# A change to a kernel

A Trainium2 kernel in raw Bass for eight cores. Each change is traced through the code before it is run; then its result is given, and at the end why.

## The inputs

From the reference program:

~~~python
D_MODEL = 1024
BATCH = 1
SEQ = 512
DEPTH = 2
N_MIXERS = 2
HEAD_DIM = 64
N_HEADS = D_MODEL // HEAD_DIM
DILATED_GROUPS = ((128, 1), (512, 4), (2048, 16))
N_GROUPS = len(DILATED_GROUPS)
ROPE_THETA = 500000.0
ROPE_DIM = HEAD_DIM // 4
BLK = 64
CONV_WIDTH = 3
FFN_HIDDEN = -(-8 * D_MODEL // (3 * 256)) * 256
NORM_EPS = 1e-6
NEG_INF = -1e30
kernel_name = "hybrid_dilated_attn_shortconv_adaln_encoder"
_drawn_inputs = setup_inputs
def setup_inputs(seed: int = 0) -> dict:
    key = jax.random.key(seed)
    ks = jax.random.split(key, 16)
    D, F = D_MODEL, FFN_HIDDEN
    n_a = (DEPTH + N_MIXERS - 1) // N_MIXERS
    n_b = DEPTH // N_MIXERS
    nrm = lambda k, shape, fan: jax.random.normal(k, shape, jnp.float32) * (fan ** -0.5)
    return {
        "x": jax.random.normal(ks[0], (BATCH, SEQ, D), jnp.float32),
        "c": jax.random.normal(ks[1], (BATCH, D), jnp.float32),
        "attn_w_qkv": nrm(ks[2], (n_a, D, N_GROUPS * 3 * D), D),
        "attn_w_o": nrm(ks[3], (n_a, D, D), D),
        "conv_w_in": nrm(ks[4], (n_b, D, 3 * D), D),
        "conv_w": nrm(ks[5], (n_b, CONV_WIDTH, D), CONV_WIDTH),
        "conv_w_out": nrm(ks[6], (n_b, D, D), D),
        "ada_w": nrm(ks[7], (DEPTH, D, 6 * D), D),
        "ada_b": 0.02 * jax.random.normal(ks[8], (DEPTH, 6 * D), jnp.float32),
        "norm_mix_g": 1.0 + 0.02 * jax.random.normal(ks[9], (DEPTH, D), jnp.float32),
        "norm_ffn_g": 1.0 + 0.02 * jax.random.normal(ks[10], (DEPTH, D), jnp.float32),
        "ffn_w_in": nrm(ks[11], (DEPTH, D, 2 * F), D),
        "ffn_w_out": nrm(ks[12], (DEPTH, F, D), F),
        "final_g": 1.0 + 0.02 * jax.random.normal(ks[13], (D,), jnp.float32),
    }
def setup_inputs(seed=0):
    import zlib
    import numpy as np
    out = dict(_drawn_inputs(seed))
    spreads = {}
    factors = {'norm_ffn_g': 2.885, 'norm_mix_g': 3.16, 'final_g': 2.779}
    for name, (base, spread) in spreads.items():
        noise = np.random.default_rng([zlib.crc32(name.encode()), seed]).standard_normal(out[name].shape)
        drawn = base * np.exp(spread * noise) if base else spread * noise
        out[name] = __import__('jax').numpy.asarray(drawn.astype(out[name].dtype))
    for name, factor in factors.items():
        out[name] = (out[name] * factor).astype(out[name].dtype)
    return out
~~~

## The kernel

This version passes the check below. Parts that the changes do not touch are left out, as marked.

~~~python
from contextlib import ExitStack
import numpy as np
import concourse.bass as bass
from concourse import mybir
F32 = mybir.dt.float32
F32R = mybir.dt.float32r
ALU = mybir.AluOpType
ACT = mybir.ActivationFunctionType
AXIS = mybir.AxisListType
P = 128
CORES = 8
D = 1024
S = 512
KT = D // P
F = 2816
FT = F // P
DH = 64
HEADS = D // DH
GROUPS = 3
EPS = 1e-6
SCALE = DH ** -0.5
NEG = -1e30
OWN = S // CORES
T = OWN + 2
REACH = 64
DILATION = (1, 4, 16)
GROUP_ORDER = (1, 2, 0)
CLASSES = 4
PER = S // CLASSES
ROWS = P // CLASSES
FROM, NQ = 16, 17
TQ = CLASSES * NQ
W0 = CLASSES * 49
CHUNK0 = W0 // 2
LEFT = CLASSES * FROM + 1
NEAR = W0 // CLASSES
AS = slice(FROM, FROM + NQ)
KLEN = {1: S, 2: S, 0: W0}
KCOL = {1: 0, 2: S, 0: 2 * S}
KEYS = 2 * S + W0
SCOL = {1: 0, 2: PER, 0: 2 * PER}
SCORES = 2 * PER + W0
QUARTERS = 4
QF = D // QUARTERS
SLAB = KT * QF
HALF = D // 2
QHEADS = HEADS // QUARTERS
RING, MORE = 7, 13
HI = 2
ARING = 5
HEAD_SLOTS = (2, 3, 4, 5)
JOBS = 12
FIRST_JOBS = 2
JOB_VEC = (1, 0, 2, 3, 4, 5, 7, 6, 8, 9, 10, 11)
QUERIES = (("Q", 1), ("Q", 2), ("Q", 0))
VALUE_SLABS = (("V", 1), ("V", 2))
QUARTER_SLABS = (*QUERIES, ("K", 0), ("V", 0), ("K", 1), ("K", 2))
QUARTER_SLABS_LAST = (*QUERIES, ("K", 1), ("K", 0), ("K", 2))
TILES = (*(("Q", g, 0) for _, g in QUERIES), ("K", 0, 0), ("K", 0, 1), ("V", 0, 0),
         *(("K", g, part) for g in (1, 2) for part in (0, 1)))
TILES_LAST = (*(("Q", g, 0) for _, g in QUERIES), *(("K", g, part) for part in (0, 1) for g in (1, 0, 2)), ("V", 0, 0))
NT = len(TILES)
def qkv_stream():
    order = []
    for q in range(QUARTERS):
        last = q == QUARTERS - 1
        order += [(what, g, q) for what, g in (QUARTER_SLABS_LAST if last else QUARTER_SLABS)]
        if q:
            order += [(what, g, q - 1) for what, g in VALUE_SLABS]
        if last:
            order += [(what, g, q) for what, g in (("V", 0), *VALUE_SLABS)]
    return order
STREAM = qkv_stream()
SLAB_OF = {slab: n for n, slab in enumerate(STREAM)}
QKV_SLABS = len(STREAM)
ALL_TILES = TILES * (QUARTERS - 1) + TILES_LAST
QKV_TILES = len(ALL_TILES)
WO = QKV_SLABS
PAIRS = FT // 2
FFN_IN0 = WO + QUARTERS
FFN_OUT0 = FFN_IN0 + FT
CONV_IN = FFN_OUT0 + PAIRS
CONV_OUT = CONV_IN + 3 * QUARTERS
FFN_IN1 = CONV_OUT + QUARTERS
FFN_OUT1 = FFN_IN1 + FT
SLABS = FFN_OUT1 + PAIRS
SPLIT_SLABS = (("K", 1), ("K", 2))
SPLITS = [n for n in range(QKV_SLABS) if STREAM[n][:2] in SPLIT_SLABS]
SPLIT_NO = {n: i for i, n in enumerate(SPLITS)}
COLUMN_BANKS = 4
DOWN_BANK = 4
NORM_BANK = 6
SBANK, PTBANK, XBANK, OBANK, QBANK = 2, 4, 5, 7, 7
YBANKS = (4, 5, 6)
SH1, SC1, G1, SH2, SC2, G2 = (KT * n for n in range(6))
L1 = 6 * KT
GATES = (G1, G2, L1 + G1, L1 + G2)
SHIFTS = (SH2, L1 + SH1, L1 + SH2)
SCALES = (SC1, SC2, L1 + SC1, L1 + SC2)
ALL_T, OWN_T = slice(0, T), slice(1, OWN + 1)
COLS = (ALL_T, ALL_T, OWN_T, OWN_T)
GROUPS_OF = (QUARTERS, 2, QUARTERS, 2)
BEFORE = (0, 4, 6, 10)
SLOT_CHUNKS = ((0, 0, 1, 1, 1, 1, 2, 2, 3, 2), *((1, 0, 1, 1, 1, 2, 4, 3, 4, 3),) * 2, (1, 0, 1, 3, 2, 3, 3, 2, 4, 0),
               (0, 3, 3, 0, 2))
CHUNKS = [divmod(c, KT) for c in range(JOBS * KT)]
CHUNK_SLOT = [slot for slot, n in enumerate(sum(SLOT_CHUNKS, ())) for _ in range(n)]
CHUNK_LEAD = 4
HEAD_CHUNKS = FIRST_JOBS * KT
SLAB_0_AFTER = HEAD_CHUNKS - 4
assert len(CHUNK_SLOT) + HEAD_CHUNKS == len(CHUNKS)
def tile_slab(j):
    what, g, _ = ALL_TILES[j]
    return SLAB_OF[what, g, j // NT]
def last_tile(n):
    if n >= QKV_SLABS:
        return QKV_TILES + n - QKV_SLABS + 1
    return max(j for j in range(QKV_TILES) if tile_slab(j) == n) + 1
def chunk_buffers():
    slots, before, uses, last, count = [], [], [], {}, {}
    for c in range(JOBS * KT):
        slot = c % (ARING + 2 * len(HEAD_SLOTS)) if c < HEAD_CHUNKS else (c - HEAD_CHUNKS) % ARING
        slots.append(slot)
        before.append(last.get(slot))
        last[slot] = c
        count[slot] = count.get(slot, 0) + 1
        uses.append(count[slot])
    return slots, before, uses
ADA_SLOT, ADA_BEFORE, ADA_USE = chunk_buffers()
def head_chunks(slot):
    own = [ARING + 2 * HEAD_SLOTS.index(slot) + i for i in range(2)]
    return max(c for c in range(HEAD_CHUNKS) if ADA_SLOT[c] in own) + 1
def mix_steps():
    steps = []
    for q in range(QUARTERS - 1):
        steps += [(q, slice(0, 4), k, slice(2 * rp, 2 * rp + 2)) for k in range(KT) for rp in (0, 1)]
    for heads in (slice(0, 2), slice(2, 4)):
        steps += [(QUARTERS - 1, heads, k, slice(0, CLASSES)) for k in range(KT)]
    return steps
MIXES = mix_steps()
MIXES_TO = [max(i for i, step in enumerate(MIXES) if step[0] == q) + 1 for q in range(QUARTERS)]
def attention_slots():
# ... lines 143 to 145 left out
    for q in range(QUARTERS):
# ... lines 147 to 151 left out
        else:
            s, t, o, mixes = (-3, 0), (-1, -1, 2, 2), 4, ((0, 4), (1, 4), (2, 4), (3, 4))
        for i, slot in enumerate(s):
            at["S"].setdefault(base + slot, []).append(2 * q + i)
        for i, slot in enumerate(t):
            at["T"].setdefault(base + slot, []).append(QHEADS * q + i)
        for slot, n in mixes:
# ... lines 159 to 162 left out
AT = attention_slots()
SLOTS = max(AT["O"]) + 1
def release_time(n):
    if n >= QKV_SLABS:
        return SLOTS + n - QKV_SLABS + 1
    what, g, q = STREAM[n]
    if (what, g) in VALUE_SLABS:
        return min(slot for slot, quarters in AT["O"].items() if q in quarters) + 0.7
    return last_tile(n)
LAST_KEYS = QKV_TILES - 1
MORE_TIMES = (LAST_KEYS,) * 6 + (SLOTS - 1,) * 2 + (SLOTS - 0.3,) * 2 + (SLOTS,) * 3
assert len(MORE_TIMES) == MORE
def raw_buffers():
    free = {k: k - RING for k in range(RING)}
    free |= {RING + i: time for i, time in enumerate(MORE_TIMES)}
    slots, before, uses, times, last = [], [], [], [], {}
    for n in range(SLABS):
        slot = min(free, key=lambda k: (free[k], k))
# ... lines 181 to 187 left out
def hi_buffers():
    slots, before, last = {}, {}, {}
    for i, n in enumerate(SPLITS):
        slot = slots[n] = i % HI
        before[n] = last.get(slot)
        last[slot] = n
    return slots, before
RAW_SLOT, RAW_BEFORE, RAW_USE, RAW_TIME = raw_buffers()
HI_SLOT, HI_BEFORE = hi_buffers()
def chunk_time(c):
    before = ADA_BEFORE[c]
    free = CHUNK_SLOT[before - HEAD_CHUNKS] + 1 if before >= HEAD_CHUNKS else 0
    slot = CHUNK_SLOT[c - HEAD_CHUNKS]
    return max(free, slot - CHUNK_LEAD) - (0.5 if slot >= QKV_TILES else 0)
def chunks_before(n):
    return sum(chunk_time(c) < RAW_TIME[n] for c in range(HEAD_CHUNKS, len(CHUNKS)))
SPLIT_AHEAD = ((4, 6),) * (QUARTERS - 1) + ((1, 3),)
HIGHS_AT = {NT * q + slot: [SPLITS[2 * q + i]] for q in range(QUARTERS) for i, slot in enumerate(SPLIT_AHEAD[q])}
AT["W"] = {QKV_TILES + 1: [WO, WO + 1], QKV_TILES + 2: [WO + 2], QKV_TILES + 3: [WO + 3]}
TURN_QUERIES = len(QUERIES)
def encoder(nc, xT, xown, cb, wstream, adaw, adab, gains, convw, masks, rope, ident, edges, yout):
    with ExitStack() as ctx:
        at = [(nc.sbuf_base + 63) // 64 * 64]
        def sb(name, shape, dt=F32):
            t = nc.alloc_sbuf_tensor_at(name, shape, dt, offset=at[0])
            at[0] += (4 * int(np.prod(shape[1:])) + 63) // 64 * 64
            return t
        def sem(name):
            return ctx.enter_context(nc.semaphore(name))
        ring_at = at[0]
        raw1 = sb("w_raw", [P, RING, SLAB])
        whi1_at = at[0]
        whi1 = sb("w_hi", [P, HI, SLAB], F32R)
# ... lines 221 to 228 left out
        K = sb("keys", [P, 2, KEYS])
        PT = sb("probs_t", [P, CLASSES, 2, QHEADS, NQ])
# ... lines 231 to 253 left out
        gain = sb("gains", [P, 5 * KT])
        aff = sb("mod_gain", [P, 4 * KT])
        cw = sb("conv_w", [P, 3 * KT])
        edge = sb("edges", [P, 2])
        idn = sb("ident", [P, P])
        eps = sb("eps", [P, 1])
        warm = sb("table_load", [1, 8])
        nmax = sb("neg_max", [P, 2])
        turn = sb("turn", [P, 2])
        den = sb("denom", [P, 2])
        rden = sb("denom_inv", [P, 2])
        assert at[0] <= nc.sbuf_usable_end, (at[0], nc.sbuf_usable_end)
        at[0] = ring_at
        wlo1 = sb("w_lo", [P, RING, SLAB], F32R)
        raw2 = []
        for i, a in enumerate((h_at, h_at + 4 * SLAB, h_at + 8 * SLAB, h_at + 12 * SLAB, whi1_at, whi1_at + 4 * SLAB,
                               tok_at, tok_at + 4 * SLAB, y_at, y_at + 4 * SLAB,
                               ada_at, ada_at + 4 * SLAB, ada_at + 8 * SLAB)):
            at[0] = a
            raw2.append(sb(f"w_raw_more{i}", [P, SLAB]))
        assert y_at + 8 * SLAB <= rope_at and ada_at + 12 * SLAB <= y_at
        at[0] = y_at
        xall = sb("x_all", [P, KT, S])
        assert at[0] <= rope_at
        at[0] = tok_at
        sqall = sb("squares_all", [P, KT, S])
        at[0] = k_at
        stdall = sb("rms_all", [P, 2, S])
        assert at[0] <= k_end
        at[0] = rot_at
        x = sb("x_own", [P, KT, T])
        assert at[0] <= rot_end
        at[0] = near_at
        squares = sb("squares", [P, KT, T])
        scaled = sb("x_scaled", [P, KT, T])
        h = sb("h_own", [P, KT, T])
        hid = sb("hidden", [P, FT, T])
        gate = sb("gate", [P, 2, 2, T])
        ctok = sb("conv_c", [P, 2, 2, T])
        cu = sb("conv_cu", [P, 2, 2, T])
        z = sb("conv_z", [P, 2, OWN])
        y_in = sb("conv_y", [P, KT, OWN])
        std = sb("rms", [P, T])
        rstd = sb("rms_inv", [P, T])
        assert at[0] <= ada_at
        ps = ctx.enter_context(nc.psum_tensor("ps", [P, 8, 512], F32))
        flat = ps[:, :, :].rearrange("p b n -> p (b n)")
        raw_in = [sem(f"raw_in{i}") for i in range(RING + MORE)]
        ada_in = [sem(f"ada_in{i}") for i in range(ARING + 2 * len(HEAD_SLOTS))]
        x_in = [sem(f"x_in{i}") for i in range(4)]
        xown_in = sem("xown_in")
        small_in = sem("small_in")
        ident_in = sem("ident_in")
        tables_in = sem("tables_in")
        cond_ready = sem("cond_ready")
        setup = sem("setup")
        zeroed = sem("zeroed")
        mod_ready = sem("mod_ready")
        sqall_ready = sem("sqall_ready")
        ssqall_ready = sem("ssqall_ready")
        stdall_ready = sem("stdall_ready")
        xnall_ready = sem("xnall_ready")
        gain_ready = sem("gain_ready")
        hall_ready = sem("hall_ready")
        hwin_ready = sem("hwin_ready")
        xt_done = sem("xt_done")
        xt_ready = sem("xt_ready")
        hhi_ready = sem("hhi_ready")
        hlo_dve = sem("hlo_dve")
        hi_ready = sem("hi_ready")
        lo_ready = sem("lo_ready")
        tile_done = sem("tile_done")
        qk_read = sem("qk_read")
        qk_ready = sem("qk_ready")
        v_ready = sem("v_ready")
        s_done = sem("s_done")
        s_read = sem("s_read")
        exp_done = sem("exp_done")
        prob_ready = sem("prob_ready")
        pt_done = sem("pt_done")
        pt_ready = sem("pt_ready")
        y_done = sem("y_done")
        y_ready = sem("y_ready")
        pv_done = sem("pv_done")
        o_ready = sem("o_ready")
        link_dve = sem("link_dve")
        gate_ready = sem("gate_ready")
        c_ready = sem("c_ready")
        cu_ready = sem("cu_ready")
        y_made = sem("y_made")
        x_upd = sem("x_upd")
        sq_ready = sem("sq_ready")
        ssq_ready = sem("ssq_ready")
        std_ready = sem("std_ready")
        h_ready = sem("h_ready")
        hid_ready = sem("hid_ready")
        fin_ready = sem("fin_ready")
        out_done = sem("out_done")
        down_half = sem("down_half")
        bank_of, bank_read, rotation, uses = {}, {}, {}, []
        for j, (what, g, part) in enumerate(ALL_TILES):
            q = j // NT
            if what == "Q":
                bank_of[j] = QBANK
            else:
                bank_of[j] = len(uses) % 2
                bank_read[j] = uses[-2] if len(uses) >= 2 else None
            if what == "K" or (what, g) == QUERIES[-1]:
                rotation[j] = len(rotation) + 1
            if what == "K":
                uses.append((qk_read, rotation[j]))
            elif what == "V":
                uses.append((v_ready, q + 1))
        QK_QUARTER = 1 + 2 * GROUPS
        def keys_ready(pair):
            q, half_ = divmod(pair, 2)
            return max(rotation[j] for j in range(q * NT, q * NT + NT) if ALL_TILES[j][::2] == ("K", half_))
        def hi(n, cols):
            return whi1[:, HI_SLOT[n], cols]
        def lo(n, cols):
            return wlo1[:, RAW_SLOT[n], cols]
        def raw(n, cols):
            i = RAW_SLOT[n]
            return raw1[:, i, cols] if i < RING else raw2[i - RING][:, cols]
        def ada(c):
            i = ADA_SLOT[c]
            if i < ARING:
                return aring[:, i, :]
            slot, a = divmod(i - ARING, 2)
            return raw1[:, HEAD_SLOTS[slot], a * D:a * D + D]
        def by_class(t, m):
            return t.rearrange("p (r m) -> p r m", m=m)
        def split(n):
            return n in SPLIT_NO
        def half(i):
            return slice(DH * i, DH * i + DH)
        def group(i, g):
            n = KT // GROUPS_OF[i]
            return range(n * g, n * g + n)
        def column_bank(n, first):
            return (n - first) % COLUMN_BANKS
        ALL = slice(0, SLAB)
        HALVES = (slice(0, SLAB // 2), slice(SLAB // 2, SLAB))
        FREED = ((tile_done, LAST_KEYS),) * 6 + ((y_done, len(MIXES)),) * 2 + ((pv_done, QUARTERS),) * 2 + (
            (mod_ready, JOBS * KT),) * 3
        block = ctx.enter_context(nc.Block())
        @block.sync
        def _(sp):
            def load_slab(n):
                slot = RAW_SLOT[n]
                before = RAW_BEFORE[n]
                if before is not None and (before >= QKV_SLABS or STREAM[before][:2] not in VALUE_SLABS):
                    sp.wait_ge(tile_done, last_tile(before))
                elif before is not None:
                    sp.wait_ge(pv_done, STREAM[before][2] + 1)
                elif slot in HEAD_SLOTS:
                    sp.wait_ge(mod_ready, head_chunks(slot))
                elif slot >= RING:
                    sp.wait_ge(*FREED[slot - RING])
                for c in HALVES:
                    sp.dma_start(raw(n, c), wstream[n][:, c]).then_inc(raw_in[slot], 16)
            def load_chunk(c):
                if ADA_BEFORE[c] is not None:
                    sp.wait_ge(mod_ready, ADA_BEFORE[c] + 1)
                sp.dma_start(ada(c), adaw[CHUNKS[c]]).then_inc(ada_in[ADA_SLOT[c]], 16)
            sp.dma_start(cond[:, :], cb).then_inc(small_in, 16)
            sp.dma_start(bias[:, :], adab).then_inc(small_in, 16)
            sp.dma_start(gain[:, :], gains).then_inc(small_in, 16)
            sp.dma_start(idn[:, :], ident).then_inc(ident_in, 16)
            for i in range(4):
                sp.dma_start(xall[:, 2 * i:2 * i + 2, :], xT[:, 2 * i:2 * i + 2, :]).then_inc(x_in[i], 16)
            for c in range(HEAD_CHUNKS):
                if c == SLAB_0_AFTER:
                    load_slab(0)
                load_chunk(c)
            load_slab(1)
            for dst, src in ((cosT, rope[0]), (sinT, rope[1]), (mask, masks), (cw, convw), (edge, edges)):
                sp.dma_start(dst[:, :], src).then_inc(tables_in, 16)
            c = HEAD_CHUNKS
            for n in range(2, SLABS):
                while c < HEAD_CHUNKS + chunks_before(n):
                    load_chunk(c)
                    c += 1
                load_slab(n)
                if n == WO + 1:
                    sp.wait_ge(qk_ready, QUARTERS * QK_QUARTER)
                    sp.dma_start(x[:, :, :], xown).then_inc(xown_in, 16)
            for i in range(2):
                sp.wait_ge(fin_ready, i + 1)
                sp.dma_start(yout[:, 4 * i:4 * i + 4, :], h[:, 4 * i:4 * i + 4, OWN_T]).then_inc(out_done, 16)
            sp.wait_ge(out_done, 32)
        @block.scalar
        def _(act):
            highs_done = [0]
            def highs(upto):
                for n in range(highs_done[0], upto + 1):
                    highs_done[0] = n + 1
                    if not split(n):
                        continue
                    if HI_BEFORE[n] is not None:
                        act.wait_ge(tile_done, last_tile(HI_BEFORE[n]))
                    act.wait_ge(raw_in[RAW_SLOT[n]], 16 * len(HALVES) * RAW_USE[n])
                    nc.scalar.copy(hi(n, ALL), raw(n, ALL)).then_inc(hi_ready, 1)
            act.wait_ge(small_in, 48)
            nc.scalar.activation(cond[:, :], cond[:, :], ACT.Silu).then_inc(cond_ready, 1)
            for k in range(KT):
                act.wait_ge(x_in[k // 2], 16)
                nc.scalar.activation(sqall[:, k, :], xall[:, k, :], ACT.Square).then_inc(sqall_ready, 1)
            act.wait_ge(setup, 1)
            act.wait_ge(ssqall_ready, 1)
            nc.scalar.activation(stdall[:, 0, :], ps[:, NORM_BANK, :], ACT.Sqrt, bias=eps[:, 0:1],
                                 scale=1.0 / D).then_inc(stdall_ready, 1)
            act.wait_ge(gain_ready, 1)
            for k in range(KT):
                act.wait_ge(xnall_ready, k + 1)
                act.wait_ge(mod_ready, KT + k + 1)
                shift, scale = modv[:, SH1 + k:SH1 + k + 1], aff[:, k:k + 1]
                nc.scalar.activation(by_class(hwin[:, k, :], NEAR), by_class(xall[:, k, :], PER)[:, :, 0:NEAR], ACT.Identity,
                                     bias=shift, scale=scale).then_inc(hwin_ready, 1)
                nc.scalar.activation(hh[:, k, :], xall[:, k, :], ACT.Identity, bias=shift, scale=scale).then_inc(hhi_ready, 1)
            def take_turned(k):
                act.wait_ge(xt_done, k + 1)
                nc.scalar.copy(htok[:, :, k * P:k * P + P],
                               ps[:, XBANK + k % 2, :].rearrange("p (r n) -> p r n", r=CLASSES)).then_inc(xt_ready, 1)
            def take_probs(hd):
                act.wait_ge(s_read, hd + 1)
                b = hd % 2
                nc.scalar.activation(probs[:, b, :], probs[:, b, :], ACT.Exp, bias=nmax[:, b:b + 1], scale=-1.0,
                                     accum_out=den[:, b:b + 1]).then_inc(exp_done, 1)
            def take_pt(hd):
                q, h = divmod(hd, QHEADS)
                act.wait_ge(pt_done, hd + 1)
                if h == 0 and q:
                    act.wait_ge(y_done, MIXES_TO[q - 1])
                    act.wait_ge(pv_done, q)
                bank = PTBANK + h % 2
                far = ps[:, bank, 0:2 * P].rearrange("p (g r n) -> p r g n", g=2, r=CLASSES)
                near = ps[0:CHUNK0, bank, 2 * P:4 * P].rearrange("p (c r n) -> p c r n", c=2, r=CLASSES)
                nc.scalar.copy(PT[:, :, :, h, :], far[:, :, :, 0:NQ]).then_inc(pt_ready, 1)
                nc.scalar.copy(PT0[:, h, :, :].rearrange("p c (r a) -> p c r a", r=CLASSES),
                               near[:, :, :, 0:NQ]).then_inc(pt_ready, 1)
            def take_mixed(i):
                q, heads, k, classes = MIXES[i]
                act.wait_ge(y_done, i + 1)
                if q:
                    act.wait_ge(pv_done, q)
                r, n = classes.stop - classes.start, heads.stop - heads.start
                src = ps[:, YBANKS[i % 3], 0:2 * r * n * NQ]
                dst = mixed[:, k, classes, :, :]
# ... lines 503 to 508 left out
            def take_o(q):
                act.wait_ge(pv_done, q + 1)
                nc.scalar.copy(o_all[:, 2 * q:2 * q + 2, :].rearrange("p i (a r) -> p i r a", r=CLASSES),
                               ps[:, OBANK, 0:2 * TQ].rearrange("p (i r a) -> p i r a", i=2, r=CLASSES)).then_inc(o_ready, 1)
            for j in range(SLOTS):
# ... lines 514 to 530 left out
                if j < QKV_TILES and ALL_TILES[j][0] == "V":
                    q = j // NT
                    act.wait_ge(tile_done, j + 1)
                    if q >= 2:
                        act.wait_ge(pv_done, q - 1)
                    nc.scalar.copy(V0[:, q % 2, :, :],
                                   ps[0:CHUNK0, bank_of[j], :].rearrange("p (a n) -> p a n", a=2)).then_inc(v_ready, 1)
            warmed = [0]
            def load_table(function):
                nc.scalar.activation(warm[:, warmed[0]:warmed[0] + 1], eps[0:1, 0:1], function)
                warmed[0] += 1
            def square(i):
                for g in range(GROUPS_OF[i]):
                    act.wait_ge(x_upd, BEFORE[i] + g + 1)
                    ks = slice(group(i, g).start, group(i, g).stop)
                    nc.scalar.activation(squares[:, ks, COLS[i]], x[:, ks, COLS[i]], ACT.Square).then_inc(sq_ready, 1)
                act.wait_ge(ssq_ready, i + 1)
                nc.scalar.activation(std[:, COLS[i]], ps[:, NORM_BANK, COLS[i]], ACT.Sqrt, bias=eps[:, 0:1],
                                     scale=1.0 / D).then_inc(std_ready, 1)
            def gates(layer, first):
                for i in range(PAIRS):
                    n, c = first + 2 * i, layer * PAIRS + i
                    act.wait_ge(tile_done, last_tile(n))
                    if c >= 2:
                        act.wait_ge(hid_ready, c - 1)
                    cols = COLS[1 + 2 * layer]
                    m = cols.stop - cols.start
                    nc.scalar.activation(gate[:, c % 2, :, cols],
                                         ps[:, column_bank(n, first), 0:2 * m].rearrange("p (a m) -> p a m", a=2),
                                         ACT.Silu).then_inc(gate_ready, 1)
            load_table(ACT.Sqrt)
            square(0)
            load_table(ACT.Silu)
            gates(0, FFN_IN0)
            load_table(ACT.Sqrt)
            square(1)
            for i in range(QUARTERS):
                n = CONV_IN + 3 * i
                act.wait_ge(tile_done, last_tile(n))
                if i >= 2:
                    act.wait_ge(cu_ready, i - 1)
                nc.scalar.copy(ctok[:, i % 2, :, :], ps[:, column_bank(n, CONV_IN), 0:2 * T].rearrange(
                    "p (a m) -> p a m", a=2)).then_inc(c_ready, 1)
# ... lines 574 to 579 left out
        def _(dve):
            links, lows_done = [0], [0]
            def link(ins):
                links[0] += 1
                ins.then_inc(link_dve, 1)
                dve.wait_ge(link_dve, links[0])
            def lows(upto):
                for n in range(lows_done[0], upto + 1):
                    lows_done[0] = n + 1
                    if not split(n):
                        continue
                    dve.wait_ge(hi_ready, SPLIT_NO[n] + 1)
                    nc.vector.tensor_tensor(lo(n, ALL), raw(n, ALL), hi(n, ALL).bitcast(F32),
                                            ALU.subtract).then_inc(lo_ready, 1)
            def chunk(c):
                job, k = CHUNKS[c]
                dve.wait_ge(ada_in[ADA_SLOT[c]], 16 * ADA_USE[c])
                m = KT * JOB_VEC[job] + k
                nc.vector.tensor_tensor_reduce(ada(c), ada(c), cond[:, :], 1.0, bias[:, m:m + 1], ALU.mult, ALU.add,
                                               modv[:, m:m + 1]).then_inc(mod_ready, 1)
            def mod_gain(i, vec):
                g = slice(KT * i, KT * i + KT)
                dve.wait_ge(mod_ready, KT * JOB_VEC.index(vec // KT) + KT)
                nc.vector.scalar_tensor_tensor(out=aff[:, g], in0=modv[:, vec:vec + KT], scalar=1.0, in1=gain[:, g],
                                               op0=ALU.add, op1=ALU.mult).then_inc(gain_ready, 1)
                dve.wait_ge(gain_ready, i + 1)
# ... lines 606 to 630 left out
            def rotate(j):
                count = rotation[j]
                what, g, part = ALL_TILES[j]
                dve.wait_ge(tile_done, j + 1)
                n = KLEN[g] if what == "K" else 2 * GROUPS * TQ
# ... lines 636 to 642 left out
                else:
                    to = K[:, part, KCOL[g]:KCOL[g] + n]
                    if not g:
                        src2, a2, b2 = (by_class(t, NEAR) for t in (src, a, b))
# ... lines 647 to 653 left out
            def masked(hd):
                b = hd % 2
                dve.wait_ge(s_done, hd // 2 + 1)
                if hd >= 2:
                    dve.wait_ge(pt_done, hd - 1)
                nc.vector.memset(turn[:, b:b + 1], 0.0)
                nc.vector.tensor_tensor_reduce(probs[:, b, :], ps[:, SBANK + b, 0:SCORES], mask[:, :], -SCALE, 3e38,
                                               ALU.add, ALU.min, nmax[:, b:b + 1]).then_inc(s_read, 1)
            def normalise(hd):
                b = hd % 2
                dve.wait_ge(exp_done, hd + 1)
                link(nc.vector.reciprocal(rden[:, b:b + 1], den[:, b:b + 1]))
                nc.vector.tensor_scalar(probs[:, b, :], probs[:, b, :], rden[:, b:b + 1], None,
                                        ALU.mult).then_inc(prob_ready, 1)
            dve.wait_ge(tables_in, 5 * 16)
            for j in range(SLOTS):
                chunks = [HEAD_CHUNKS + i for i, slot in enumerate(CHUNK_SLOT) if slot == j]
                for pair in AT["S"].get(j, ()):
                    masked(2 * pair)
# ... lines 673 to 687 left out
            def by_k(t, first, k, m):
                return t[:, first + k.start:first + k.stop].unsqueeze(2).broadcast_to([P, k.stop - k.start, m])
            def residual(i, g, bank):
                cols = COLS[i]
                m = cols.stop - cols.start
                for c, k in enumerate(group(i, g)):
                    last = nc.vector.scalar_tensor_tensor(out=x[:, k, cols], in0=ps[:, bank, c * m:c * m + m],
                                                          scalar=modv[:, GATES[i] + k:GATES[i] + k + 1],
                                                          in1=x[:, k, cols], op0=ALU.mult, op1=ALU.add)
                last.then_inc(x_upd, 1)
# ... lines 698 to 716 left out
            def gated(layer, first):
                cols = COLS[1 + 2 * layer]
                m = cols.stop - cols.start
                for i in range(PAIRS):
                    n, c = first + 2 * i + 1, layer * PAIRS + i
                    dve.wait_ge(tile_done, last_tile(n))
                    dve.wait_ge(gate_ready, c + 1)
                    nc.vector.tensor_tensor(hid[:, 2 * i:2 * i + 2, cols], gate[:, c % 2, :, cols],
                                            ps[:, column_bank(n, first), 0:2 * m].rearrange("p (a m) -> p a m", a=2),
                                            ALU.mult).then_inc(hid_ready, 1)
            def down(i, n):
                for g in range(2):
                    if g:
                        dve.wait_ge(tile_done, last_tile(n))
                    else:
                        dve.wait_ge(down_half, i // 2 + 1)
                    residual(i, g, DOWN_BANK + g)
            mod_gain(1, SC2)
            mod_gain(2, L1 + SC1)
            mod_gain(3, L1 + SC2)
            dve.wait_ge(xown_in, 16)
            for g in range(QUARTERS):
                dve.wait_ge(tile_done, last_tile(WO + g))
                residual(0, g, column_bank(WO + g, WO))
            norm(0)
            gated(0, FFN_IN0)
            down(1, CONV_IN - 1)
            norm(1)
            for i in range(QUARTERS):
                n, b = CONV_IN + 3 * i, i % 2
                dve.wait_ge(tile_done, last_tile(n + 1))
                dve.wait_ge(c_ready, i + 1)
                nc.vector.tensor_tensor(cu[:, b, :, :], ctok[:, b, :, :], ps[:, column_bank(n + 1, CONV_IN), 0:2 * T].rearrange(
                    "p (a m) -> p a m", a=2), ALU.mult).then_inc(cu_ready, 1)
                dve.wait_ge(cu_ready, i + 1)
                ends = cu[:, b, :, 0:T:T - 1]
                link(nc.vector.tensor_tensor(ends, ends, edge[:, :].unsqueeze(1).broadcast_to([P, 2, 2]), ALU.mult))
                for w in range(3):
                    for a in (0, 1):
                        tap = cw[:, 3 * (2 * i + a) + w:3 * (2 * i + a) + w + 1]
                        src = cu[:, b, a, w:w + OWN]
                        if w == 0:
                            ins = nc.vector.tensor_scalar(z[:, a, :], src, tap, None, ALU.mult)
                        else:
                            ins = nc.vector.scalar_tensor_tensor(out=z[:, a, :], in0=src, scalar=tap, in1=z[:, a, :],
                                                                 op0=ALU.mult, op1=ALU.add)
                    link(ins)
                dve.wait_ge(tile_done, last_tile(n + 2))
                nc.vector.tensor_tensor(y_in[:, 2 * i:2 * i + 2, :], z[:, :, :],
                                        ps[:, column_bank(n + 2, CONV_IN), 0:2 * OWN].rearrange("p (a m) -> p a m", a=2),
                                        ALU.mult).then_inc(y_made, 1)
            for g in range(QUARTERS):
                dve.wait_ge(tile_done, last_tile(CONV_OUT + g))
                residual(2, g, column_bank(CONV_OUT + g, CONV_OUT))
            norm(2)
            gated(1, FFN_IN1)
            down(3, SLABS - 1)
            norm(3)
        @block.tensor
        def _(pe):
            def weights(n):
                if split(n):
                    pe.wait_ge(lo_ready, SPLIT_NO[n] + 1)
                else:
                    pe.wait_ge(raw_in[RAW_SLOT[n]], 16 * len(HALVES) * RAW_USE[n])
            def turn_tokens(k):
                pe.wait_ge(hall_ready, k + 1)
                if k >= 2:
                    pe.wait_ge(xt_ready, k - 1)
                for r in range(CLASSES):
                    last = nc.tensor.transpose(ps[:, XBANK + k % 2, r * P:r * P + P], xall[:, k, r * P:r * P + P],
                                               idn[:, :])
                last.then_inc(xt_done, 1)
            def scores(pair):
                q, part = divmod(pair, 2)
                pe.wait_ge(qk_ready, keys_ready(pair))
                pe.wait_ge(zeroed, 1)
                if pair:
                    pe.wait_ge(s_read, 2 * pair)
                for i, g in enumerate(GROUP_ORDER):
                    n = PER if g else W0
                    for r in range(CLASSES):
                        key = KCOL[g] + (r * PER if g else 0)
                        for b in (0, 1):
                            last = nc.tensor.matmul(ps[r * ROWS:r * ROWS + NQ, SBANK + b, SCOL[g]:SCOL[g] + n],
                                                    queries[half(b), 2 * i + part, r * NQ:r * NQ + NQ],
                                                    K[half(b), part, key:key + n], start=True, stop=True)
                last.then_inc(s_done, 1)
            def mixed_before(hd):
                at = min(slot for slot, heads in AT["T"].items() if hd in heads)
                return sum(len(steps) for slot, steps in AT["Y"].items() if slot < at)
            def transpose(hd):
                b = hd % 2
                pe.wait_ge(prob_ready, hd + 1)
                if hd >= 2:
                    pe.wait_ge(pt_ready, 2 * (hd - 1))
                if mixed_before(hd):
                    pe.wait_ge(y_ready, mixed_before(hd))
                for i in range(4):
                    n, col = (P, i * P) if i < 2 else (CHUNK0, 2 * P + (i - 2) * CHUNK0)
                    last = nc.tensor.transpose(ps[0:n, PTBANK + b, i * P:i * P + P], probs[:, b, col:col + n], idn[:, :])
                last.then_inc(pt_done, 1)
            def mix(i):
                q, heads, k, classes = MIXES[i]
                pe.wait_ge(pt_ready, 2 * (QHEADS * q + heads.stop))
                if i >= 3:
                    pe.wait_ge(y_ready, i - 2)
                n = 2 * (heads.stop - heads.start) * NQ
                for r in range(classes.start, classes.stop):
                    c = (r - classes.start) * n
                    to = slice(c, c + n)
                    probs_of = PT[:, r, :, heads, :].rearrange("p g h n -> p g (h n)")
                    if n < P:
                        for b in (0, 1):
                            w = slice(k * P + b * DH, k * P + b * DH + DH)
                            last = nc.tensor.matmul(ps[half(b), YBANKS[i % 3], to], htok[:, r, w], probs_of,
                                                    start=True, stop=True)
                    else:
# ... lines 835 to 837 left out
            def values(q):
                pe.wait_ge(y_ready, MIXES_TO[q])
                pe.wait_ge(v_ready, q + 1)
                for pair in (0, 1):
                    for g in (1, 2):
                        n = SLAB_OF["V", g, q]
                        weights(n)
                        for k in range(KT):
                            for b in (0, 1):
                                h = 2 * pair + b
                                w = slice(k * QF + h * DH, k * QF + h * DH + DH)
                                nc.tensor.matmul(ps[half(b), OBANK, pair * TQ:pair * TQ + TQ], raw(n, w),
                                                 mixed[:, k, :, (g - 1) * QHEADS + h, :],
                                                 start=(g == 1 and k == 0), stop=False)
                    for c in (0, 1):
                        for b in (0, 1):
                            h = 2 * pair + b
                            last = nc.tensor.matmul(ps[half(b), OBANK, pair * TQ:pair * TQ + TQ],
                                                    V0[:, q % 2, c, h * DH:h * DH + DH], PT0[:, h, c, :],
                                                    start=False, stop=(c == 1))
                last.then_inc(pv_done, 1)
            def three(out_, a_hi, a_lo, b_hi, b_lo, first, stop):
                nc.tensor.matmul(out_, a_hi, b_hi, start=first, stop=False)
                nc.tensor.matmul(out_, a_lo, b_hi, start=False, stop=False)
                return nc.tensor.matmul(out_, a_hi, b_lo, start=False, stop=stop)
            def tile(j):
                what, g, part = ALL_TILES[j]
                q, n, bank = j // NT, tile_slab(j), bank_of[j]
                if (what, g) == QUERIES[0] and q:
                    pe.wait_ge(qk_read, rotation[(q - 1) * NT + len(QUERIES) - 1])
                    if q >= 2:
                        pe.wait_ge(o_ready, q - 1)
                if what != "Q" and bank_read[j] is not None:
                    pe.wait_ge(*bank_read[j])
                weights(n)
                if what == "Q":
                    for pair in (0, 1):
                        i = 2 * GROUP_ORDER.index(g) + pair
                        for k in range(KT):
                            if j == 0:
                                pe.wait_ge(hwin_ready, k + 1)
                            for b in (0, 1):
                                w = slice(k * QF + pair * P + b * DH, k * QF + pair * P + b * DH + DH)
                                last = nc.tensor.matmul(ps[half(b), bank, i * TQ:i * TQ + TQ], raw(n, w),
                                                        by_class(hwin[:, k, :], NEAR)[:, :, AS], start=(k == 0), stop=(k == KT - 1))
                elif what == "V":
                    for a in (0, 1):
                        for k in range(KT):
                            w = slice(k * QF, k * QF + QF)
                            t = slice(a * CHUNK0, a * CHUNK0 + CHUNK0)
                            last = nc.tensor.matmul(ps[0:CHUNK0, bank, a * QF:a * QF + QF], hwin[:, k, t], raw(n, w),
                                                    start=(k == 0), stop=(k == KT - 1))
                else:
                    for k in range(KT):
                        w = slice(k * QF + part * P, k * QF + part * P + P)
                        if g:
                            if j < NT:
                                pe.wait_ge(hlo_dve, k + 1)
                            last = three(ps[:, bank, :], hi(n, w), lo(n, w), hh[:, k, :], hl[:, k, :],
                                         k == 0, k == KT - 1)
                        else:
                            last = nc.tensor.matmul(ps[:, bank, 0:W0], raw(n, w), hwin[:, k, :], start=(k == 0),
                                                    stop=(k == KT - 1))
                last.then_inc(tile_done, 1)
            def clear(bank, n):
                for b in (0, 1):
                    nc.tensor.matmul(ps[half(b), bank, 0:n], zeros[:, :], cosT[:, 0:n], start=True, stop=False)
            def output(n, ks):
                bank = column_bank(n, WO)
                weights(n)
                if ks.start == 0:
                    clear(bank, 2 * T)
                for blk in (0, 1):
                    for k in ks:
                        for b in (0, 1):
                            w = slice(k * QF + blk * P + b * DH, k * QF + blk * P + b * DH + DH)
                            last = nc.tensor.matmul(ps[half(b), bank, blk * T:blk * T + T], raw(n, w), o_all[:, k, ALL_T],
                                                    start=False, stop=(blk == 1 and k == KT - 1))
                return last
            pe.wait_ge(setup, 1)
            for k in range(KT):
                pe.wait_ge(sqall_ready, k + 1)
                for b in (0, 1):
                    last = nc.tensor.matmul(ps[half(b), NORM_BANK, :], ones[:, :], sqall[:, k, :], start=(k == 0),
                                            stop=(k == KT - 1))
            last.then_inc(ssqall_ready, 1)
            pe.wait_ge(ident_in, 16)
            for j in range(SLOTS):
                for q in AT["O"].get(j, ()):
# ... lines 927 to 931 left out
                for n in AT["W"].get(j, ()):
                    if n - WO < 2:
                        pe.wait_ge(*uses[n - WO - 2])
                    pe.wait_ge(o_ready, QUARTERS - 1)
                    output(n, range(KT - 2))
                for i in AT["Y"].get(j, ()):
# ... lines 938 to 942 left out
            def column(n, src, cols, bank, ready=None, per=1, read=None):
                weights(n)
                if read is not None:
                    pe.wait_ge(*read)
                m = cols.stop - cols.start
                for blk in (0, 1):
                    for k in range(KT):
                        if blk == 0 and ready is not None and k % per == 0:
                            pe.wait_ge(ready[0], ready[1] + k // per + 1)
                        for b in (0, 1):
                            w = slice(k * QF + blk * P + b * DH, k * QF + blk * P + b * DH + DH)
                            last = nc.tensor.matmul(ps[half(b), bank, blk * m:blk * m + m], raw(n, w), src[:, k, cols],
                                                    start=(k == 0), stop=(k == KT - 1))
                last.then_inc(tile_done, 1)
            def square_sums(i, g):
                pe.wait_ge(sq_ready, BEFORE[i] + g + 1)
                for k in group(i, g):
                    for b in (0, 1):
                        last = nc.tensor.matmul(ps[half(b), NORM_BANK, COLS[i]], ones[:, :], squares[:, k, COLS[i]],
                                                start=(k == 0), stop=(k == KT - 1))
                if g == GROUPS_OF[i] - 1:
                    last.then_inc(ssq_ready, 1)
            def ffn(layer, first, out):
# ... lines 966 to 975 left out
                for t in range(PAIRS):
                    n = out + t
                    weights(n)
                    pe.wait_ge(hid_ready, layer * PAIRS + t + 1)
                    for blk in range(KT):
                        bank, c = DOWN_BANK + blk // 4, (blk % 4) * m
                        for a in (0, 1):
                            k = 2 * t + a
                            for b in (0, 1):
                                w = slice(a * D + blk * P + b * DH, a * D + blk * P + b * DH + DH)
                                last = nc.tensor.matmul(ps[half(b), bank, c:c + m], raw(n, w), hid[:, k, cols],
                                                        start=False, stop=(k == FT - 1 and blk % 4 == 3))
                        if t == PAIRS - 1 and blk == 3:
# ... lines 989 to 992 left out
            for i in range(QUARTERS):
                pe.wait_ge(o_ready, QUARTERS)
                output(WO + i, range(KT - 2, KT)).then_inc(tile_done, 1)
            for g in range(QUARTERS):
                square_sums(0, g)
            ffn(0, FFN_IN0, FFN_OUT0)
            def conv_read(j):
                if j < COLUMN_BANKS:
                    return None
                before, its = divmod(j - COLUMN_BANKS, 3)
                return (c_ready, cu_ready, y_made)[its], before + 1
            for j in range(3 * QUARTERS):
                i, part = divmod(j, 3)
                column(CONV_IN + j, h, OWN_T if part == 2 else ALL_T, column_bank(CONV_IN + j, CONV_IN),
                       (h_ready, 2) if j == 0 else None, 4, conv_read(j))
            for i in range(QUARTERS):
# ... lines 1009 to 1014 left out
def core_tokens(core):
    return (OWN * core - LEFT + np.arange(S)) % S
def core_constants(core):
# ... lines 1018 to 1021 left out
    for r in range(CLASSES):
        for a in range(NQ):
# ... lines 1024 to 1026 left out
            for g in range(GROUPS):
                kt = by_class[r] if g else near
                seen = ((qt - kt) % DILATION[g] == 0) & (np.abs(qt - kt) <= REACH * DILATION[g])
                row[SCOL[g]:SCOL[g] + len(kt)] = np.where(seen, 0, NEG)
    half = DH // 8
    inv = np.float32(500000.0) ** (-np.arange(half, dtype=np.float32) * np.float32(2.0 / (DH // 4)))
    ang = (by_class.reshape(-1).astype(np.float32)[None, :] * inv[:, None]).astype(np.float32)
    rope = np.zeros((2, P, S), np.float32)
    rope[0] = 1
    for head in (0, DH):
        for part, sign in ((0, -1), (half, 1)):
            rope[0, head + part:head + part + half] = np.cos(ang)
            rope[1, head + part:head + part + half] = sign * np.sin(ang)
    edges = np.ones((P, 2), np.float32)
    edges[:, 0] = core != 0
    edges[:, 1] = core != CORES - 1
    return masks.reshape(P, SCORES), rope, edges
def column_slabs(w):
    n = w.shape[1] // QF
    return w.reshape(KT, P, n, QF).transpose(2, 1, 0, 3).reshape(n, P, SLAB)
# ... lines 1047 to 1052 left out
    def ffn(w_in, w_out):
        g, u = column_slabs(w_in[:, :F]), column_slabs(w_in[:, F:])
        out.append(np.stack([g, u], axis=1).reshape(FT, P, SLAB))
        out.append(w_out.reshape(PAIRS, 2, P, D).transpose(0, 2, 1, 3).reshape(PAIRS, P, SLAB))
# ... lines 1057 to 1064 left out
def feature_major(v):
    return np.ascontiguousarray(v.reshape(-1, P).T)
def kernel(x, c, attn_w_qkv, attn_w_o, conv_w_in, conv_w, conv_w_out, ada_w, ada_b, norm_mix_g, norm_ffn_g,
# ... lines 1068 to 1074 left out
    shared = {
        "cb": np.broadcast_to(a["c"][0], (P, D)),
        "wstream": weight_stream(a["attn_w_qkv"][0], a["attn_w_o"][0], a["ffn_w_in"], a["ffn_w_out"],
                                 a["conv_w_in"][0], a["conv_w_out"][0]),
        "adaw": vecs[list(JOB_VEC)],
# ... lines 1080 to 1095 left out
    args = [nc.dram_tensor(k, v.shape, mybir.dt.from_np(v.dtype), kind="ExternalInput").ap()
            for k, v in maps[0].items()]
    args.append(nc.dram_tensor("y", (P, KT, OWN), F32, kind="ExternalOutput").ap())
# ... lines 1099 to 1102 left out
~~~

## The check

Each version is built for the chip and then run in the instruction-level simulator with its race detector on. The run must end, and the outputs must be finite and agree with the reference within bounds. A version can fail by a data race, a semaphore race, a deadlock, NaN or inf, wrong values, a read of memory that it has not written, or a refusal by the build. The simulator fills memory that was never written with NaN and refuses most reads of bytes that still belong to an earlier tile. The race detector takes semaphore waits and drains, with what follows from them, as order. Queue order serves between TensorE's matmuls and transposes, except in the row-tile case below; on another engine it does not order a compute instruction's write after an earlier compute instruction's read, whatever the distance. It also counts as data races, when nothing orders them, two engines on one PSUM bank and 32-partition quadrant, reads included; two matmuls from different row tiles of one tiling mode into one bank and quadrant; and two Pool instructions in which different Q7 cores both read or both write the same 16 partitions, the cores being counted from each operand's start partition. A wait on an engine's compute instruction covers its earlier compute instructions. Most reads of SBUF or PSUM bytes last written under another tensor's name are refused, padding included.

## Change 1, to the kernel above

~~~diff
--- before.py
+++ after.py
@@ -298,7 +298,7 @@
         assert at[0] <= ada_at
         ps = ctx.enter_context(nc.psum_tensor("ps", [P, 8, 512], F32))
         flat = ps[:, :, :].rearrange("p b n -> p (b n)")
-        raw_in = [sem(f"raw_in{i}") for i in range(RING + MORE)]
+        half_in = [[sem(f"half{c}_in{i}") for i in range(RING + MORE)] for c in (0, 1)]
         ada_in = [sem(f"ada_in{i}") for i in range(ARING + 2 * len(HEAD_SLOTS))]
         x_in = [sem(f"x_in{i}") for i in range(4)]
         xown_in = sem("xown_in")
@@ -393,6 +393,7 @@
         def column_bank(n, first):
             return (n - first) % COLUMN_BANKS
         ALL = slice(0, SLAB)
+        IN_FLIGHT, PACED_FROM = 3, FFN_IN0
         HALVES = (slice(0, SLAB // 2), slice(SLAB // 2, SLAB))
         FREED = ((tile_done, LAST_KEYS),) * 6 + ((y_done, len(MIXES)),) * 2 + ((pv_done, QUARTERS),) * 2 + (
             (mod_ready, JOBS * KT),) * 3
@@ -410,8 +411,11 @@
                     sp.wait_ge(mod_ready, head_chunks(slot))
                 elif slot >= RING:
                     sp.wait_ge(*FREED[slot - RING])
-                for c in HALVES:
-                    sp.dma_start(raw(n, c), wstream[n][:, c]).then_inc(raw_in[slot], 16)
+                for i, c in enumerate(HALVES):
+                    if n >= PACED_FROM:
+                        m, part = divmod(2 * n + i - IN_FLIGHT, 2)
+                        sp.wait_ge(half_in[part][RAW_SLOT[m]], 16 * RAW_USE[m])
+                    sp.dma_start(raw(n, c), wstream[n][:, c]).then_inc(half_in[i][slot], 16)
             def load_chunk(c):
                 if ADA_BEFORE[c] is not None:
                     sp.wait_ge(mod_ready, ADA_BEFORE[c] + 1)
@@ -452,7 +456,8 @@
                         continue
                     if HI_BEFORE[n] is not None:
                         act.wait_ge(tile_done, last_tile(HI_BEFORE[n]))
-                    act.wait_ge(raw_in[RAW_SLOT[n]], 16 * len(HALVES) * RAW_USE[n])
+                    for c in (0, 1):
+                        act.wait_ge(half_in[c][RAW_SLOT[n]], 16 * RAW_USE[n])
                     nc.scalar.copy(hi(n, ALL), raw(n, ALL)).then_inc(hi_ready, 1)
             act.wait_ge(small_in, 48)
             nc.scalar.activation(cond[:, :], cond[:, :], ACT.Silu).then_inc(cond_ready, 1)
@@ -778,7 +783,8 @@
                 if split(n):
                     pe.wait_ge(lo_ready, SPLIT_NO[n] + 1)
                 else:
-                    pe.wait_ge(raw_in[RAW_SLOT[n]], 16 * len(HALVES) * RAW_USE[n])
+                    for c in (0, 1):
+                        pe.wait_ge(half_in[c][RAW_SLOT[n]], 16 * RAW_USE[n])
             def turn_tokens(k):
                 pe.wait_ge(hall_ready, k + 1)
                 if k >= 2:
~~~

### Trace

1. The diff, hunk by hunk.
   - Hunk 1 replaces the list `raw_in` (one semaphore per raw slot, `RING + MORE` = 20) with `half_in`, two lists of 20.
   - Hunk 2 adds `IN_FLIGHT, PACED_FROM = 3, FFN_IN0`.
   - Hunk 3 changes `load_slab` on SP: half `i` of slab `n` increments `half_in[i][slot]`. From `FFN_IN0` on, each half DMA first waits on an earlier half.
   - Hunk 4 changes `highs` on ScalarE: one wait becomes two.
   - Hunk 5 changes `weights` on TensorE in the same way.
   - No buffer, PSUM bank, shape or operand is altered.

2. Semaphore count. `raw_in` 20 becomes 40, `ada_in` is 5 + 8 = 13 and `x_in` is 4. The single ones from `xown_in` to `down_half` number about 49. The total is about 106, up from about 86. The Trainium skill's overview page gives 256 hardware semaphores per NeuronCore, so even with a reserve of some dozens the build has room. No SBUF is added, so no space sum is needed.

3. Leftover users of the old name. Does anything still read `raw_in`? In the printed code it stood in the allocation, in `load_slab`, in `highs` and in `weights`, and all four are changed. `lows` waits on `hi_ready`, `column`, `output`, `values` and `tile` go through `weights(n)`, and so does the printed part of `ffn`. Parts of `ffn` and of the slot loops are left out; the verdict does not rest on them.

4. Name scopes. `load_slab` is a nested function, so its `i`, `c`, `m` and `part` are locals. The outer SP loop keeps `c` as its chunk counter (`c = HEAD_CHUNKS`, `c += 1`), and a local in `load_slab` does not touch it; the old code had a local `c` there too. In `highs` the new `for c in (0, 1)` is local and `n` stays intact for `hi(n, ALL)`. In `weights`, `c` is local and `n` is the argument. `part` is an int used as an index of `half_in`, which has two lists.

5. Counts. Each use of a slot formerly brought 2 × 16 = 32, and the wait was `16 * len(HALVES) * RAW_USE[n]`. Now each list gets 16 per use, and the wait is `16 * RAW_USE[n]` in each. The body that fills `RAW_USE` is left out, but the old wait of 32 × use fixes it as a count from 1 of slabs in the slot. First use: half0 reaches 16 and half1 reaches 16, waits 16 and 16. Third use: 48 and 48. The counts agree. The increment of 16 on a DMA is legal.

6. Slab numbers. The QKV stream has 7 + 9 + 9 + (6 + 2 + 3) = 36 slabs, so `WO` = 36, `FFN_IN0` = 40, `FFN_OUT0` = 62, `CONV_IN` = 73, `CONV_OUT` = 85, `FFN_IN1` = 89, `FFN_OUT1` = 111, `SLABS` = 122.

7. Pacing by hand.
   - n = 40, i = 0: 80 − 3 = 77, so m = 38, part = 1. SP waits for the second half of slab 38.
   - n = 40, i = 1: 81 − 3 = 78, so m = 39, part = 0.
   - n = 41, i = 0: 79, so m = 39, part = 1.
   - n = 80, i = 1: 158, so m = 79, part = 0.
   - n = 121, i = 0: 239, so m = 119, part = 1; i = 1: 240, so m = 120, part = 0.

   Every target is the half issued three halves earlier on the same SP stream, never the current or a later one. Index m never falls below 38, so no negative index wraps.

8. Can the pacing wait hang? It waits on a DMA already issued. DMA engines do not wait on semaphores; waits sit on the issuing sequencer. The DMA for m was issued after its release wait passed, so it completes without help from SP or any compute engine. The value `16 * RAW_USE[m]` is exactly what that half brings the semaphore to, given all earlier uses landed. No cycle can form. The extra delay on SP only postpones later loads. It also postpones remaining ada chunks and `load_slab`'s release waits, but each of those depends on earlier work that needs only slabs already issued: the stream order is the order of consumption in the FFN and convolution. The `xown` load comes at n == `WO + 1` = 37, before pacing begins.

9. Could the pacing wait be met by a different increment? For that, a later DMA on `half_in[part][RAW_SLOT[m]]` would have to be in flight at the wait. Later users of m's slot are slabs above m. At n = 40, i = 0 the candidate is slab 39 in slab 38's slot. Even if the two slots were equal, `load_slab(39)` would first have waited for `tile_done` at `last_tile(38)`, by which point 38 had landed. In the other case, n shares the slot of n − 1 at i = 1, and n's first half on `half_in[0][slot]` is then in flight. It was issued only after the release wait for n − 1, so the count 16 × use of n − 1 had been reached before. That wait would already be satisfied in order, not by the newcomer. Moreover, `min(free, ...)` over up to 20 slots makes adjacent slabs share only when one slot frees first. No ambiguous wait arises.

10. Ordinary consumers: can the next use's increment come before a wait of the present use? Next load of a non-value slot waits `sp.wait_ge(tile_done, last_tile(before))`. TensorE passed both half waits in `weights` before the matmul that increments `tile_done`. For `WO` slabs, `output` calls `weights(n)` twice, and the increment is attached only after the second call, so both precede the release. For value slabs the release is `pv_done`, after `weights(n)` in `values(q)`.

11. Split slabs. TensorE waits `lo_ready`, which follows `hi_ready` on VectorE, which follows ScalarE's copy. ScalarE now waits on both halves before `nc.scalar.copy(hi(n, ALL), raw(n, ALL))`. VectorE reads `raw(n, ALL)` behind `hi_ready`, whose producer followed both waits. Both halves of bytes are thus covered on all three engines, and the release through `tile_done` carries ScalarE's waits.

12. Writes over reads. The release waits in `load_slab` stand before the loop over halves and are untouched, including `FREED` and `head_chunks(slot)`. Slots 2 to 5 hold ada chunks first, counted on `ada_in`, so no half semaphore is touched by them. A new DMA into half `c` is ordered behind the old DMA into the same half, since the old full count was waited for before release.

13. Do two DMAs in flight ever share one semaphore? Half 0 and half 1 of one use are now apart, and successive uses are separated by step 10. The DMA page's warning about a shared semaphore filling early is therefore met more strictly than before.

14. Weighing. No fault was found. The riskiest new access is SP's `half_in[part][RAW_SLOT[m]]` wait; it is closed by m and part naming a half issued three halves earlier, and by the `tile_done` release wait that keeps a later increment off that semaphore. Remaining doubt lies in left-out lines and in the semaphore limit. The forecast is a pass.

Verdict before the run: it passes the check (chance of passing: 95 in 100).

### Result

The version passed the check. It also gave the right result on a Trainium2 chip.

## Why change 1 passed

A near version failed with a semaphore race:

~~~text
SemaphoreRace: SP (I-426) waits for semaphore $103 raw_in3 >= 176, which can be met by SP (I-420) (incremented it to 176) and also by SP (I-421) (incremented it to 192): on hardware the wait may pass after either.
~~~

From that version to this one:

~~~diff
--- before.py
+++ after.py
@@ -299,5 +299,5 @@
         ps = ctx.enter_context(nc.psum_tensor("ps", [P, 8, 512], F32))
         flat = ps[:, :, :].rearrange("p b n -> p (b n)")
-        raw_in = [sem(f"raw_in{i}") for i in range(RING + MORE)]
+        half_in = [[sem(f"half{c}_in{i}") for i in range(RING + MORE)] for c in (0, 1)]
         ada_in = [sem(f"ada_in{i}") for i in range(ARING + 2 * len(HEAD_SLOTS))]
         x_in = [sem(f"x_in{i}") for i in range(4)]
@@ -415,6 +415,6 @@
                     if n >= PACED_FROM:
                         m, part = divmod(2 * n + i - IN_FLIGHT, 2)
-                        sp.wait_ge(raw_in[RAW_SLOT[m]], 32 * (RAW_USE[m] - 1) + 16 * (part + 1))
-                    sp.dma_start(raw(n, c), wstream[n][:, c]).then_inc(raw_in[slot], 16)
+                        sp.wait_ge(half_in[part][RAW_SLOT[m]], 16 * RAW_USE[m])
+                    sp.dma_start(raw(n, c), wstream[n][:, c]).then_inc(half_in[i][slot], 16)
             def load_chunk(c):
                 if ADA_BEFORE[c] is not None:
@@ -457,5 +457,6 @@
                     if HI_BEFORE[n] is not None:
                         act.wait_ge(tile_done, last_tile(HI_BEFORE[n]))
-                    act.wait_ge(raw_in[RAW_SLOT[n]], 16 * len(HALVES) * RAW_USE[n])
+                    for c in (0, 1):
+                        act.wait_ge(half_in[c][RAW_SLOT[n]], 16 * RAW_USE[n])
                     nc.scalar.copy(hi(n, ALL), raw(n, ALL)).then_inc(hi_ready, 1)
             act.wait_ge(small_in, 48)
@@ -783,5 +784,6 @@
                     pe.wait_ge(lo_ready, SPLIT_NO[n] + 1)
                 else:
-                    pe.wait_ge(raw_in[RAW_SLOT[n]], 16 * len(HALVES) * RAW_USE[n])
+                    for c in (0, 1):
+                        pe.wait_ge(half_in[c][RAW_SLOT[n]], 16 * RAW_USE[n])
             def turn_tokens(k):
                 pe.wait_ge(hall_ready, k + 1)
~~~

The weak place is the new pacing wait, which asks for one half of a slab. With `IN_FLIGHT` = 3, at n = 41, i = 0 SP waits for part 1 of slab 39. At i = 1 it waits for part 0 of slab 40, although part 1 of slab 40 has already been issued.

The near version put both halves on `raw_in[slot]` and waited for `32 * (RAW_USE[m] - 1) + 16 * (part + 1)`. The message's 176 is 32 × 5 + 16: use 6, part 0. I-420 brings 176, and I-421, the other half of that slab, brings 192 = 32 × 6. Both are in flight at I-426, so increments of the second half can satisfy the wait for the first. The rule is the message's; the Trainium skill's DMA page says the same of two DMAs in flight on one semaphore.

Here `.then_inc(half_in[i][slot], 16)` gives each half its own count, and SP waits on `half_in[part][RAW_SLOT[m]]` for `16 * RAW_USE[m]`. The next increment there belongs to a later slab in the slot, held behind the `tile_done` wait, since every paced m is at least 38 and so past the value slabs. `highs` and `weights` wait on both lists, so the whole slab has landed.

The original kernel waited only for the full 32 per use, so there it did not matter which half landed first.

The trace in hindsight. The forecast was right. Steps 7, 9 and 13 decided it: 7 shows which half is awaited, 9 rules out a later slab's increment, and 13 says "Half 0 and half 1 of one use are now apart", the very point on which the near version failed. Step 14 names the right wait but credits the release waits and leaves out that separation. The recounts hold: 49 single semaphores, 106 in all against 86, and 122 slabs. The result settles step 2's doubt about the semaphore limit and step 3's about an unseen user of `raw_in`. Step 8's claim that later loads need only slabs already issued rested partly on the left-out `raw_buffers` and `ffn`; the completed runs bear it out.

To carry over. When a change adds a wait for one of several DMAs that share a semaphore, check whether a later DMA on that semaphore is ordered neither after the wait nor after the increments that the wait counts; if so, the intermediate count does not identify the transfer: give each one so in flight its own semaphore, or wait for the full count of them all, as the original kernel did.
